# A change to a kernel

A Trainium2 kernel in Tile for eight cores. Each change is traced through the code before it is run; then its result is given, and at the end why.

## The inputs

From the reference program:

~~~python
D_MODEL = 1024
BATCH = 1
SEQ = 1024
DEPTH = 1
HEAD_DIM = 64
N_HEADS_DIL = 8
N_HEADS_FOX = 8
D_DIL = N_HEADS_DIL * HEAD_DIM
D_FOX = N_HEADS_FOX * HEAD_DIM
D_MIX = D_DIL + D_FOX
D_IN = 3 * D_DIL + 3 * D_FOX + N_HEADS_FOX
DILATED_BRANCHES = ((128, 1), (512, 4), (2048, 16))
SEG = 128
BLOCK_Q = 128
N_BUCKETS = 32
MAX_DISTANCE = 2048
N_GROUPS = 4
EXPERTS_PER_GROUP = 8
N_EXPERTS = N_GROUPS * EXPERTS_PER_GROUP
TOP_K_IN_GROUP = 2
D_EXPERT = 256
EPS = 1e-6
SCALE = HEAD_DIM ** -0.5
NEG_INF = -1e30
kernel_name = "hymba_dilated_fox_hmoe_layer"
_drawn_inputs = setup_float32
def setup_float32(seed: int = 0) -> dict:
    key = jax.random.key(0)
    ks = jax.random.split(key, 20)
    f32 = jnp.float32
    nrm = lambda k, shape, s: jax.random.normal(k, shape, f32) * s
    return {
        "x": nrm(ks[0], (BATCH, SEQ, D_MODEL), 1.0),
        "w_in": nrm(ks[1], (DEPTH, D_MODEL, D_IN), D_MODEL ** -0.5),
        "b_forget": 2.0 + nrm(ks[2], (DEPTH, N_HEADS_FOX), 0.5),
        "attn_norm": 1.0 + nrm(ks[3], (DEPTH, D_MODEL), 0.02),
        "out_norm_dil": 1.0 + nrm(ks[4], (DEPTH, D_DIL), 0.02),
        "out_norm_fox": 1.0 + nrm(ks[5], (DEPTH, D_FOX), 0.02),
        "w_out": nrm(ks[6], (DEPTH, D_MIX, D_MODEL), D_MIX ** -0.5),
        "ffn_norm": 1.0 + nrm(ks[7], (DEPTH, D_MODEL), 0.02),
        "w_router_group": nrm(ks[8], (DEPTH, D_MODEL, N_GROUPS), D_MODEL ** -0.5),
        "b_router_group": nrm(ks[9], (DEPTH, N_GROUPS), 0.01),
        "w_router_expert": nrm(ks[10], (DEPTH, D_MODEL, N_EXPERTS), D_MODEL ** -0.5),
        "b_router_expert": nrm(ks[11], (DEPTH, N_EXPERTS), 0.01),
        "w_expert_gate": nrm(ks[12], (DEPTH, N_EXPERTS, D_MODEL, D_EXPERT), D_MODEL ** -0.5),
        "w_expert_up": nrm(ks[13], (DEPTH, N_EXPERTS, D_MODEL, D_EXPERT), D_MODEL ** -0.5),
        "w_expert_down": nrm(ks[14], (DEPTH, N_EXPERTS, D_EXPERT, D_MODEL), D_EXPERT ** -0.5),
        "rel_bias": nrm(ks[15], (N_BUCKETS, N_HEADS_DIL), 0.5),
        "final_norm": 1.0 + nrm(ks[16], (D_MODEL,), 0.02),
    }
def setup_float32(seed=0):
    import zlib
    import numpy as np
    out = dict(_drawn_inputs(seed))
    spreads = {}
    factors = {'out_norm_dil': 3.134,
     'out_norm_fox': 3.173,
     'ffn_norm': 2.757,
     'b_router_group': 6.914,
     'b_router_expert': 4.002,
     'final_norm': 2.867}
    for name, (base, spread) in spreads.items():
        noise = np.random.default_rng([zlib.crc32(name.encode()), seed]).standard_normal(out[name].shape)
        drawn = base * np.exp(spread * noise) if base else spread * noise
        out[name] = __import__('jax').numpy.asarray(drawn.astype(out[name].dtype))
    for name, factor in factors.items():
        out[name] = (out[name] * factor).astype(out[name].dtype)
    return out
def setup_inputs():
    return {k: jnp.asarray(v).astype(jnp.bfloat16) for k, v in setup_float32(0).items()}
~~~

## The kernel

This version passes the check below. Parts that the changes do not touch are left out, as marked.

~~~python
import math
import numpy as np
import ml_dtypes
import concourse.bass as bass
from concourse.libnrt import PhysicalAddress, get_dma_mask_from_physical, logical_to_physical_core_id
from concourse import mybir
dt = mybir.dt
ALU = mybir.AluOpType
ACT = mybir.ActivationFunctionType
AX = mybir.AxisListType
BF, F16, F32, U32 = dt.bfloat16, dt.float16, dt.float32, dt.uint32
ALL = ("core_a", "core_b", "hbm")
GROUPS = [list(range(8))]
DBG = None
def input_shard_spec():
    return {}
def _bucket_tables():
    d = np.arange(-127, 1025)
    dc = np.maximum(d, 1).astype(np.float32)
    large = 16 + (np.log(dc / np.float32(16)) / np.float32(math.log(2048 / 16)) * np.float32(16)).astype(np.int32)
    bucket = np.where(d < 16, np.maximum(d, 0), np.minimum(large, 31))
    onehot = np.zeros((32, 1152), np.float32)
    onehot[bucket, np.arange(1152)] = 1.0
    onehot[:, d < 0] = 0.0
    cnt = ((d <= 128).astype(int) + ((d % 4 == 0) & (d <= 512)) + (d % 16 == 0)).astype(np.float64)
    logc = np.where((d >= 0) & (cnt > 0), np.log(np.maximum(cnt, 1)), -1e30).astype(np.float32)
    return onehot, logc[None, :]
def kernel(tc, ins, outs):
    nc = tc.nc
    pid = nc.partition_id()
    V, A, G, PE, SP = nc.vector, nc.scalar, nc.gpsimd, nc.tensor, nc.sync
    bf = ml_dtypes.bfloat16
    def dbg(name, ap):
        if DBG is not None and name in DBG:
            SP.dma_start(out=DBG[name], in_=ap)
# ... lines 36 to 40 left out
    iota_np = np.tile(np.arange(128, dtype=np.float32)[None, :], (128, 1))
# ... lines 42 to 54 left out
    before_d = nc.inline_tensor(before_np, name="before")
# ... lines 56 to 61 left out
    with (
        tc.sbuf_pool(name="per", bufs=1) as per,
        tc.tile_pool(name="dram", bufs=1, space=bass.MemoryType.DRAM) as dram,
    ):
        def P(shape, dtype, name, bufs=1):
            return per.tile(shape, dtype, name=name, tag=name, bufs=bufs)
        patt = tc.sbuf_pool(name="patt", bufs=1, side="right")
        at = patt.__enter__()
        pa = tc.sbuf_pool(name="pa", bufs=1)
        a = pa.__enter__()
        def T(shape, dtype, name, bufs=1):
            return a.tile(shape, dtype, name=name, tag=name, bufs=bufs)
# ... lines 74 to 77 left out
        def load_w(eng, i, k0=0, k1=8):
            eng.dma_start(
                out=wraw[:, k0:k1, i * 64 : (i + 1) * 64],
                in_=w_in[0, k0 * 128 : k1 * 128, bass.ds(pid * 64 + offs[i], 64)].rearrange("(k p) c -> p k c", p=128),
            )
        def load_xT(hf, k0, nk):
            SP.dma_start_transpose(
                out=xT[:, k0 : k0 + nk, hf * 512 : (hf + 1) * 512],
                in_=x_in[0, hf * 512 : (hf + 1) * 512, k0 * 128 : (k0 + nk) * 128],
            )
# ... lines 88 to 121 left out
        iota, valsc, identh = ch[:, 0:128], ch[:, 128:224], ch[:, 224:352]
        tile0, tile3, iotam = ch[:, 352:384], ch[:, 384:392], ch[:, 392:520]
        QH, QL, KH, KL = (P([128, 1024], BF, n) for n in ("QH", "QL", "KH", "KL"))
        VR, VL = P([128, 8, 128], F16, "VR"), P([128, 8, 128], F16, "VL")
        W = P([128, 1024], F32, "W")
        NB = P([128, 1024], F32, "NB")
# ... lines 128 to 133 left out
        bv = dram.tile([1, 1152], F32, name="bv", tag="bv")
        Y = [dram.tile([384, 1024], BF, name=f"Y{e}", tag=f"Y{e}") for e in range(3)]
        H2 = dram.tile([1024, 1026], BF, name="H2", tag="H2")
# ... lines 137 to 140 left out
        def wprep(c0, c1, eng):
            for k in range(8):
                A.activation(out=whi[:, k, c0:c1], in_=wraw[:, k, c0:c1], func=ACT.Copy, scale=an[:, k : k + 1])
                eng.scalar_tensor_tensor(out=wlo[:, k, c0:c1], in0=wraw[:, k, c0:c1], scalar=an[:, k : k + 1], in1=whi[:, k, c0:c1], op0=ALU.mult, op1=ALU.subtract)
# ... lines 145 to 161 left out
        def acc():
            return pss.tile([128, 512], F32, name="s", tag="s")
        def bank(pool, name):
            return pool.tile([128, 512], F32, name=name, tag=name)
# ... lines 166 to 181 left out
        def qkproj(hf):
            sl = slice(hf * 512, (hf + 1) * 512)
            pp = [acc(), acc()]
            for k in range(8):
                for c in range(2):
                    for j, w in enumerate([whi, wlo]):
                        PE.matmul(pp[c][:], w[:, k, c * 128 : (c + 1) * 128], xT[:, k, sl], start=(k == 0 and j == 0), stop=(k == 7 and j == 1))
            return pp
        def qkout(hf, pp):
            sl = slice(hf * 512, (hf + 1) * 512)
            rb_ = rbc[:, hf * 4 : hf * 4 + 4].rearrange("p r c -> p (r c)")
            t32 = [T([128, 512], F32, f"t32{c}") for c in range(2)]
            for c in range(2):
                V.scalar_tensor_tensor(out=t32[c][:], in0=pp[c][:], scalar=0.125 if c == 0 else 1.0, in1=rb_, op0=ALU.mult, op1=ALU.mult)
            for c, H in enumerate([QH, KH]):
                A.copy(H[:, sl], t32[c][:])
            for c, (H, L) in enumerate([(QH, QL), (KH, KL)]):
                (V if hf == 0 else G).tensor_tensor(out=L[:, sl], in0=t32[c][:], in1=H[:, sl], op=ALU.subtract)
        def vproj(tp):
            ps = pspt.tile([128, 2, 256], F32, name="pt", tag="pt")
            for u in range(2):
                t = tp * 2 + u
                for k in range(8):
                    for j, w in enumerate([whi, wlo]):
                        PE.matmul(ps[:, u, 0:129], xT[:, k, t * 128 : (t + 1) * 128], w[:, k, 256:385], start=(k == 0 and j == 0), stop=(k == 7 and j == 1))
            return ps
        def vout(tp, ps):
            for u in range(2):
                t = tp * 2 + u
                A.activation(out=VR[:, t, :], in_=ps[:, u, 0:128], func=ACT.Copy, scale=rstd[:, t, 0:1])
            for u in range(2):
                t = tp * 2 + u
                V.scalar_tensor_tensor(out=VL[:, t, :], in0=ps[:, u, 0:128], scalar=rstd[:, t, 0:1], in1=VR[:, t, :], op0=ALU.mult, op1=ALU.subtract)
            V.tensor_tensor(out=zf[:, tp * 2 : tp * 2 + 2], in0=ps[:, :, 128], in1=rstd[:, tp * 2 : tp * 2 + 2, 0], op=ALU.mult)
# ... lines 216 to 240 left out
        def biasvec():
            bvs = T([1, 1152], F32, "bvs")
            for c0 in range(0, 1152, 384):
                pb = bank(pso, "o")
                PE.matmul(pb[0:1, 0:384], rb[:], oh[:, c0 : c0 + 384], start=True, stop=True)
                V.tensor_tensor(out=bvs[:, c0 : c0 + 384], in0=pb[0:1, 0:384], in1=lc[:, c0 : c0 + 384], op=ALU.add)
            SP.dma_start(out=bv[:, :], in_=bvs[:])
            SP.dma_start(out=W[:], in_=bass.AP(bv.tensor, bv.offset, [[1, 128], [1, 1024]]))
        STEPS = [
# ... lines 250 to 252 left out
        def osum(h):
            if h not in opsum:
                opsum[h] = pso.tile([128, 8, 64], F32, name="o", tag="o")
            return opsum[h]
        bank_of, t_of, p_of, pt_of, ps_of, opsum = {}, {}, {}, {}, {}, {}
        def chunk(I, ci):
            n = (I + 1) * 128
            return (ci * 512, min(512, n - ci * 512)) if ci * 512 < n else None
        def s_mm(k, ci):
            work = [(h, I, chunk(I, ci)) for h, I in STEPS[k] if chunk(I, ci)]
            for h, I, _ in work:
                bank_of[h, I, ci] = acc()
            for j, (q_, k_) in enumerate([(QH, KH), (QL, KH), (QH, KL)]):
                for h, I, (c0, w) in work:
                    r = slice(h * 64, h * 64 + 64)
                    last = h == 1 and c0 + w == (I + 1) * 128
                    PE.matmul(bank_of[h, I, ci][:, 0:w], q_[r, I * 128 : (I + 1) * 128], k_[r, c0 : c0 + w], start=(j == 0), stop=(j == 2 and not last))
            for h, I, (c0, w) in work:
                if h == 1 and c0 + w == (I + 1) * 128:
                    PE.matmul(bank_of[h, I, ci][:, w - 128 : w], ident, mN, start=False, stop=True)
        def s_max(k, ci):
            for h, I in STEPS[k]:
# ... lines 275 to 277 left out
                if ci == 0:
                    t_of[h, I] = at.tile([128, 1024], F32, name=f"t{h}", tag=f"t{h}", bufs=2)
# ... lines 280 to 286 left out
        def s_exp(k):
            for h, I in STEPS[k]:
                n, ci = (I + 1) * 128, 1 if I >= 4 else 0
                p = p_of[h, I] = at.tile([128, 1024], F16, name=f"p{h}", tag=f"p{h}", bufs=3)
                A.activation(out=p[:, 0:n], in_=t_of[h, I][:, 0:n], func=ACT.Exp, scale=-1.0, bias=md[:, h, I, ci : ci + 1], accum_out=den[:, h, I : I + 1])
        def p_tr(h, I):
            pt = pt_of[h, I] = pspt.tile([128, 8, 128], F16, name="pt", tag="pt")
            for J in range(I + 1):
                PE.transpose(pt[:, J, :], p_of[h, I][:, J * 128 : (J + 1) * 128], identh)
        def p_ev(h, I):
            ps = ps_of[h, I] = at.tile([128, 8, 128], F16, name="pts", tag="pts", bufs=3)
            (A.copy if h == 1 and I >= 5 else V.tensor_copy)(ps[:, 0 : I + 1], pt_of[h, I][:, 0 : I + 1])
        def p_pv(h, I):
            o = osum(h)
            for J in range(I + 1):
                for v_ in (VR, VL):
                    PE.matmul(o[:, I, :], ps_of[h, I][:, J, :], v_[:, J, h * 64 : (h + 1) * 64], start=(J == 0 and v_ is VR), stop=(J == I and v_ is VL))
        def p_norm(h, I):
            for sl in {2: [slice(0, 3)], 5: [slice(5, 8)], 3: [slice(3, 5)]}.get(I, []):
                V.reciprocal(out=rden[:, h, sl], in_=den[:, h, sl])
                V.tensor_tensor(out=osend[h][:, sl], in0=opsum[h][:, sl], in1=rden[:, h, sl].unsqueeze(2).broadcast_to([128, sl.stop - sl.start, 64]), op=ALU.mult)
# ... lines 308 to 354 left out
        before = P([128, 8], BF, "before")
# ... lines 356 to 369 left out
        G.tensor_tensor(out=wrf[:], in0=wr[:], in1=fgc[:].unsqueeze(2).broadcast_to([128, 8, 36]), op=ALU.mult)
# ... lines 371 to 381 left out
        wo = at.tile([128, 8, 1024], BF, name="wo", tag="wo")
        G.tensor_copy(wo[0:1, 0, 0:1], KH[0:1, 0:1])
        SP.dma_start(out=wo[:], in_=ins["w_out"][0].rearrange("(k p) c -> p k c", p=128))
        wg = P([128, 4, 8, 256], BF, "wg")
        wu = P([128, 4, 8, 256], BF, "wu")
        wd = P([128, 4, 2, 1024], BF, "wd")
# ... lines 388 to 417 left out
        pa.__exit__(None, None, None)
        pb_ = tc.sbuf_pool(name="pb", bufs=1, reuse_waits="tile")
        b = pb_.__enter__()
        def B(shape, dtype, name, bufs=1):
            return b.tile(shape, dtype, name=name, tag=name, bufs=bufs)
        coll = tc.collective(replica_groups=GROUPS, shared_outs=[orecv[0][:], orecv[1][:]], sems=2)
        cc = coll.__enter__()
        V.tensor_scalar(out=padrow[:], in0=valsc[:, 0:1], scalar1=256.0, scalar2=None, op0=ALU.add)
        def send_o(h):
            inc_ = cc.remote_dma_broadcast_einops(orecv[h][:], osend[h][:], remote_sem=cc.sems[h], rearrange="R p S c -> S p R c")
            cc.wait_inc(cc.sems[h], inc_, acquire=[orecv[h][:]])
# ... lines 429 to 435 left out
        OH = [[B([128, 4, 128], BF, f"OH{h}{j}") for j in range(2)] for h in range(2)]
# ... lines 437 to 440 left out
        def m3():
            return bank(pso, "o")
        def tp3():
            return pspt.tile([128, 4, 128], F32, name="pt", tag="pt")
        if True:
            def osplit(h):
                of_ = orecv[h][:].rearrange("p r c -> p (r c)")
                for kk in range(0, 4, 2):
                    tp = tp3()
                    for k in range(kk, kk + 2):
                        PE.transpose(tp[:, k, :], of_[:, k * 128 : (k + 1) * 128], identf[:])
                    for k in range(kk, kk + 2):
                        A.activation(out=OH[h][0][:, k, :], in_=tp[:, k, :], func=ACT.Copy, scale=g2[:, h, k : k + 1])
                    for k in range(kk, kk + 2):
                        V.scalar_tensor_tensor(out=OH[h][1][:, k, :], in0=tp[:, k, :], scalar=g2[:, h, k : k + 1], in1=OH[h][0][:, k, :], op0=ALU.mult, op1=ALU.subtract)
            def onorm(h):
                junk3 = B([128, 8, 64], BF, "junk3", bufs=2)
                A.activation(out=junk3[:], in_=orecv[h][:], func=ACT.Square, accum_out=ssq3[:, h : h + 1])
                G.tensor_scalar(out=ssq3[:, h : h + 1], in0=ssq3[:, h : h + 1], scalar1=1.0 / 512, scalar2=eps_c, op0=ALU.mult, op1=ALU.add)
                G.tensor_tensor(out=rst3[:, h : h + 1], in0=ssq3[:, h : h + 1], in1=nhalf[:, 0:1], op=ALU.pow)
            def oproj(h, c, j):
                for k in range(4):
                    PE.matmul(yps[h][c][:], OH[h][j][:, k, :], wo[:, h * 4 + k, c * 512 : (c + 1) * 512], start=(j == 0 and k == 0), stop=(j == 1 and k == 3))
            def resid(c):
                cs = slice(c * 512, (c + 1) * 512)
                V.scalar_tensor_tensor(out=x1a[:, cs], in0=yps[0][c][:], scalar=rst3[:, 0:1], in1=xo[:, cs], op0=ALU.mult, op1=ALU.add)
            for e in range(3):
                SP.dma_start(out=Y[e][0:256, :].rearrange("(b p) c -> p b c", p=128), in_=zt[:].unsqueeze(1).broadcast_to([128, 2, 1024]))
            h2 = [B([128, 512], BF, f"h2{c}") for c in range(2)]
            msk = B([128, 8, 4], BF, "msk")
            cwl = B([128, 8, 4], F32, "cwl")
            mall = B([128, 8, 32], BF, "mall")
            coll = tc.collective(replica_groups=GROUPS, shared_outs=[H2[:, :], msk[:], cwl[:], mall[:]], sems=6)
            cc = coll.__enter__()
            inch = []
# ... lines 476 to 489 left out
            for c in range(2):
                cs = slice(c * 512, (c + 1) * 512)
                V.scalar_tensor_tensor(out=x1[:, cs], in0=yps[1][c][:], scalar=rst3[:, 1:2], in1=x1a[:, cs], op0=ALU.mult, op1=ALU.add)
                V.tensor_tensor(out=h2[c][:], in0=x1[:, cs], in1=fgb[:, cs], op=ALU.mult)
                inch.append(cc.remote_dma_broadcast_einops(H2[:, cs], h2[c][:], remote_sem=cc.sems[c], repeat="R p c -> S (R p) c"))
                junk4 = B([128, 512], BF, "junk4", bufs=2)
                tp = tp3()
                for k in range(4):
                    PE.transpose(tp[:, k, :], x1[:, (c * 4 + k) * 128 : (c * 4 + k + 1) * 128], identf[:])
                if c == 0:
                    oproj(1, 1, 1)
                A.activation(out=junk4[:], in_=x1[:, cs], func=ACT.Square, accum_out=ssq3[:, 2 + c : 3 + c])
                A.copy(x1T[:, c * 4 : c * 4 + 4], tp[:])
                if c == 0:
                    G.tensor_scalar(out=ssq3[:, 4:5], in0=ssq3[:, 2:3], scalar1=1.0 / 1024, scalar2=eps_c, op0=ALU.mult, op1=ALU.add)
# ... lines 505 to 518 left out
            sc = B([128, 16], F32, "sc")
            V.reduce_max(out=sc[:, 0:1], in_=lg[:, 0:4], axis=AX.X)
            V.tensor_scalar(out=sc[:, 1:2], in0=sc[:, 0:1], scalar1=-1.0, scalar2=None, op0=ALU.mult)
            ge = B([128, 4], F32, "ge")
            A.activation(out=ge[:], in_=lg[:, 0:4], func=ACT.Exp, bias=sc[:, 1:2], accum_out=sc[:, 2:3])
            pen = B([128, 4], F32, "pen")
            V.tensor_scalar(out=pen[:], in0=lg[:, 0:4], scalar1=sc[:, 0:1], scalar2=-1e30, op0=ALU.is_lt, op1=ALU.mult)
            sel = B([128, 4, 8], F32, "sel")
            V.tensor_tensor(out=sel[:], in0=lg[:, 4:36].rearrange("p (g e) -> p g e", g=4), in1=pen[:].unsqueeze(2).broadcast_to([128, 4, 8]), op=ALU.add)
            selv = sel[:].rearrange("p g e -> p (g e)")
            top = B([128, 8], F32, "top")
# ... lines 530 to 534 left out
            ee = B([128, 32], F32, "ee")
            A.activation(out=ee[:], in_=selv, func=ACT.Exp, bias=sc[:, 3:4])
            warm = B([128, 1], F32, "warm")
            A.activation(out=warm[:], in_=ee[:, 0:1], func=ACT.Silu)
            cw = B([128, 32], F32, "cw")
            V.scalar_tensor_tensor(out=cw[:], in0=selv, scalar=top[:, 1:2], in1=ee[:], op0=ALU.is_ge, op1=ALU.mult, accum_out=sc[:, 4:5])
# ... lines 541 to 544 left out
            incc = cc.remote_dma_broadcast_einops(cwl[:], cw[:], remote_sem=cc.sems[2], rearrange="R t (S e) -> S t R e")
            inca = cc.remote_dma_broadcast_einops(mall[:], smask[:], remote_sem=cc.sems[5], repeat="R p e -> S p R e")
            cc.wait_inc(cc.sems[0], inch[0], acquire=[H2[:, 0:512]])
            cc.wait_inc(cc.sems[1], inch[1], acquire=[H2[:, 512:1024]])
            cc.wait_inc(cc.sems[4], incr, acquire=[H2[:, 1024:1026]])
            cc.wait_inc(cc.sems[3], incm, acquire=[msk[:]])
            cc.wait_inc(cc.sems[2], incc, acquire=[cwl[:]])
            cc.wait_inc(cc.sems[5], inca, acquire=[mall[:]])
            coll.__exit__(None, None, None)
            manual = tc.manual_schedule(engines={mybir.EngineType.PE, mybir.EngineType.DVE, mybir.EngineType.Activation, mybir.EngineType.Pool})
            manual.__enter__()
            pp = m3()
            mflat = msk[:].rearrange("p t e -> p (t e)")
            PE.matmul(pp[:, 0:32], striu, mflat, start=True, stop=False)
            for t in range(7):
                PE.matmul(
                    pp[:, 4 * (t + 1) : 32].rearrange("p (t e) -> p t e", e=4), onesb,
                    msk[:, t, :].unsqueeze(1).broadcast_to([128, 7 - t, 4]), start=False, stop=(t == 6),
                )
            PE.matmul(pp[:, 32:64], striu, mflat, start=True, stop=True)
            V.scalar_tensor_tensor(out=pos[:], in0=mflat, scalar=-2048.0, in1=pp[:, 0:32], op0=ALU.mult, op1=ALU.add)
            pq = B([128, 32], F16, "pq")
            V.tensor_copy(pq[:], pp[:, 32:64])
            V.tensor_scalar(
                out=pos2[:].rearrange("p (e t) b -> p t e b", e=4), in0=pos[:].rearrange("p (t e) -> p t e", e=4).unsqueeze(3).broadcast_to([128, 8, 4, 2]),
                scalar1=2048.0, scalar2=None, op0=ALU.add,
            )
        for p in reversed(psum):
            p.__exit__(None, None, None)
        patt.__exit__(None, None, None)
        pc_ = tc.sbuf_pool(name="pc", bufs=1, reuse_waits="tile")
        b = pc_.__enter__()
        with (
            tc.psum_pool(name="ptx", bufs=2) as ptx,
            tc.psum_pool(name="pgu", bufs=2) as pgu,
            tc.psum_pool(name="pyd", bufs=3) as pyd,
            tc.psum_pool(name="pz", bufs=1) as pz,
        ):
            def tx32():
                return ptx.tile([128, 512], F32, name="tpx", tag="tpx")
            def tx():
                return tx32()[:].bitcast(BF).rearrange("p (k t) -> p k t", t=128)
            perm = B([128, 2, 128], BF, "perm")
            yperm = B([128, 2, 1024], BF, "yperm")
            idv = B([128, 4, 3], F32, "idv")
            ib = B([128, 4], F32, "ib")
            xr = B([128, 4], F32, "xr")
            gi = [B([128, 1], U32, f"gi{e}") for e in range(4)]
            si = [B([128, 1], U32, f"si{e}") for e in range(4)]
            xg, ohs, own, xt, slot_ps = [None] * 4, [None] * 4, [None] * 4, [None] * 4, [None]
            for e in range(4):
                oneh = ohs[e] = B([128, 8, 128], F16, f"oneh{e}")
                V.tensor_tensor(
                    out=oneh[:].rearrange("p t (a b) -> p t a b", b=2),
                    in0=iota.rearrange("p (a b) -> p a b", b=2).unsqueeze(1).broadcast_to([128, 8, 64, 2]),
                    in1=pos2[:, e * 8 : e * 8 + 8].unsqueeze(2).broadcast_to([128, 8, 64, 2]), op=ALU.is_equal,
                )
                pi = pgu.tile([128, 512], F32, name="pi", tag="pg")
                for t in range(8):
                    PE.matmul(pi[:, 0:1], oneh[:, t, :], valsc.rearrange("p (t e v) -> p t e v", t=8, e=4)[:, t, e, 0:1], start=(t == 0), stop=(t == 7))
                V.tensor_copy(gi[e][:], pi[:, 0:1])
                xg[e] = B([128, 1026], BF, f"xg{e}")
                G.indirect_dma_start(out=xg[e][:], out_offset=None, in_=H2[:, :], in_offset=bass.IndirectOffsetOnAxis(ap=gi[e][:, 0:1], axis=0))
            def slots():
                V.tensor_copy(vals[:, :, :, 2], cwl[:])
                q_ = pq[:].rearrange("p (t e) -> p t e", e=4)
                V.tensor_scalar(out=vals[:, :, :, 1], in0=q_, scalar1=31.5, scalar2=None, op0=ALU.is_lt)
                q3, hi3 = B([128, 8], F16, "q3"), B([128, 8], F16, "hi3")
                V.tensor_scalar(out=hi3[:], in0=q_[:, :, 3], scalar1=15.5, scalar2=112.0, op0=ALU.is_gt, op1=ALU.mult)
                V.tensor_tensor(out=q3[:], in0=q_[:, :, 3], in1=tile3, op=ALU.add)
                V.tensor_tensor(out=vals[:, :, 3, 0], in0=q3[:], in1=hi3[:], op=ALU.add)
                V.tensor_tensor(out=pq[:], in0=pq[:], in1=tile0, op=ALU.add)
                V.tensor_tensor(out=vals[:, :, 0:3, 0], in0=q_[:, :, 0:3], in1=vals[:, :, 0:3, 1], op=ALU.mult)
            def slots_pe():
                slot_ps[0] = pi = pgu.tile([128, 512], F32, name="pi", tag="pg")
                for e in range(4):
                    for t in range(8):
                        PE.matmul(pi[:, e * 3 : e * 3 + 3], ohs[e][:, t, :], vals[:, t, e, :], start=(t == 0), stop=(t == 7))
            def slots_a():
                pi = slot_ps[0]
                V.tensor_copy(idv[:].rearrange("p e v -> p (e v)"), pi[:, 0:12])
            def slots_b():
                V.tensor_scalar(out=ib[:], in0=idv[:, :, 1], scalar1=-1.0, scalar2=1.0, op0=ALU.mult, op1=ALU.add)
                V.scalar_tensor_tensor(out=ib[:], in0=ib[:], scalar=padrow[:, 0:1], in1=idv[:, :, 0], op0=ALU.mult, op1=ALU.add)
                for e in range(3):
                    V.tensor_copy(si[e][:], ib[:, e : e + 1])
                for a_ in range(2):
                    V.tensor_scalar(out=perm[:, a_, :], in0=iota, scalar1=float(128 * a_), scalar2=ib[:, 3:4], op0=ALU.add, op1=ALU.is_equal)
            def ranks():
                po = pgu.tile([128, 512], F32, name="pi", tag="pg")
                PE.matmul(po[:, 0:32], striu, smask[:], start=True, stop=True)
                qo = B([128, 32], F32, "qo")
                V.tensor_copy(qo[:], po[:, 0:32])
                qm = B([128, 32, 2], F16, "qm")
                V.scalar_tensor_tensor(
                    out=qm[:], in0=smask[:].unsqueeze(2).broadcast_to([128, 32, 2]), scalar=-256.0,
                    in1=qo[:].unsqueeze(2).broadcast_to([128, 32, 2]), op0=ALU.mult, op1=ALU.add,
                )
                return qo, qm
            def spill(qo):
                mw = B([128, 8, 32], BF, "mw")
                G.tensor_tensor(out=mw[:], in0=mall[:], in1=before[:].unsqueeze(2).broadcast_to([128, 8, 32]), op=ALU.mult)
                po = pgu.tile([128, 512], F32, name="pi", tag="pg")
                for t in range(8):
                    PE.matmul(po[:, 0:32], onesb, mw[:, t, :], start=(t == 0), stop=(t == 7))
                ov = B([128, 32], BF, "ov")
                gpos = B([128, 32], F32, "gpos")
                V.tensor_tensor(out=gpos[:], in0=po[:, 0:32], in1=qo[:], op=ALU.add)
                V.tensor_scalar(out=ov[:], in0=gpos[:], scalar1=127.5, scalar2=None, op0=ALU.is_gt)
                V.scalar_tensor_tensor(out=ov[:], in0=qo[:], scalar=31.5, in1=ov[:], op0=ALU.is_gt, op1=ALU.max)
                V.tensor_tensor(out=ov[:], in0=ov[:], in1=smask[:], op=ALU.mult)
                pn = pgu.tile([128, 512], F32, name="pi", tag="pg")
                PE.matmul(pn[0:1, 0:32], onesb[:, 0:1], ov[:], start=True, stop=True)
                flag = B([1, 32], F32, "flag")
                V.tensor_scalar(out=flag[:], in0=pn[0:1, 0:32], scalar1=1.0, scalar2=None, op0=ALU.min)
                nspill = B([1, 2], F32, "nspill")
                V.reduce_sum(out=nspill[:, 0:1], in_=flag[:], axis=AX.X)
                nsi = B([1, 1], mybir.dt.int32, "nsi")
                V.tensor_copy(nsi[:], nspill[:, 0:1])
                return ov, flag, nsi
            def xscale(e):
                V.tensor_tensor(out=xr[:, e : e + 1], in0=xg[e][:, 1024:1025], in1=xg[e][:, 1025:1026], op=ALU.add)
                V.tensor_scalar(out=xg[e][:, 0:1024], in0=xg[e][:, 0:1024], scalar1=xr[:, e : e + 1], scalar2=None, op0=ALU.mult)
            def xpose(e):
                tp = tx()
                for k in range(8):
                    PE.transpose(tp[:, k, :], xg[e][:, k * 128 : (k + 1) * 128], ident)
                xgT = B([128, 8, 128], BF, "xgT", bufs=2)
                V.tensor_copy(xgT[:, 0:5], tp[:, 0:5])
                A.copy(xgT[:, 5:8], tp[:, 5:8])
                return xgT
            def gateup(e, xgT):
                pg = pgu.tile([128, 512], F32, name="pg", tag="pg")[:].rearrange("p (a b) -> p a b", b=128)
                sg = B([128, 2, 128], F32, "sg", bufs=2)
                he = B([128, 2, 128], BF, "he", bufs=2)
                for c in range(2):
                    for q, wt in ((0, wg), (1, wu)):
                        for k in range(8):
                            PE.matmul(pg[:, q * 2 + c, :], wt[:, e, k, c * 128 : (c + 1) * 128], xgT[:, k, :], start=(k == 0), stop=(k == 7))
                    A.activation(out=sg[:, c], in_=pg[:, c, :], func=ACT.Silu)
                    V.tensor_tensor(out=he[:, c], in0=sg[:, c], in1=pg[:, 2 + c, :], op=ALU.mult)
                return he
            def down(e, he):
                ys = B([128, 1024], BF, "ys", bufs=2)
                for c in range(2):
                    yp = pyd.tile([128, 512], F32, name="yp", tag="yp")
                    for k in range(2):
                        PE.matmul(yp[:], he[:, k, :], wd[:, e, k, c * 512 : (c + 1) * 512], start=(k == 0), stop=(k == 1))
                    if c == 0:
                        A.activation(out=ys[:, 0:512], in_=yp[:], func=ACT.Copy, scale=idv[:, e, 2:3])
                    else:
                        V.tensor_scalar(out=ys[:, 512:1024], in0=yp[:], scalar1=idv[:, e, 2:3], scalar2=None, op0=ALU.mult)
                return ys
            def scatter(e, ys):
                G.indirect_dma_start(
                    out=Y[e][:, :], out_offset=bass.IndirectOffsetOnAxis(ap=si[e][:, 0:1], axis=0), in_=ys[:], in_offset=None, oob_is_err=True,
                )
                send(e)
            def send(e):
                i_ = cc.remote_dma_broadcast_einops(yr[e][:], Y[e][0:256, :], remote_sem=cc.sems[e], rearrange="R (S q) (j c) -> S (j q) R c", sizes={"j": 4})
                cc.wait_inc(cc.sems[e], i_, acquire=[yr[e][:]])
            def permute(e, ys):
                for a_ in range(2):
                    for c in range(2):
                        yp = pyd.tile([128, 512], F32, name="yp", tag="yp") if a_ == 0 else tx32()
                        PE.matmul(yp[:], perm[:, a_, :], ys[:, c * 512 : (c + 1) * 512], start=True, stop=True)
                        if c == 0:
                            A.copy(yperm[:, a_, 0:512], yp[:])
                        else:
                            V.tensor_copy(yperm[:, a_, 512:1024], yp[:])
                i_ = 0
                for j in range(4):
                    i_ += cc.remote_dma_broadcast_einops(
                        yr[e][32 * j : 32 * j + 32], yperm[:, :, j * 256 : (j + 1) * 256], remote_sem=cc.sems[e], rearrange="R (S u) a c -> S (a u) R c",
                    )
                cc.wait_inc(cc.sems[e], i_, acquire=[yr[e][:]])
            def ownhot(e):
                own[e] = B([128, 8, 128], BF, f"own{e}")[:] if e < 2 else xg[e - 2][:, 0:1024].rearrange("p (x q) -> p x q", q=128)
                V.tensor_tensor(
                    out=own[e].rearrange("p x (a b) -> p x a b", b=2),
                    in0=iotam.rearrange("p (a b) -> p a b", b=2).unsqueeze(1).broadcast_to([128, 8, 64, 2]),
                    in1=qm[:].rearrange("p (x e) b -> p x e b", e=4)[:, :, e, :].unsqueeze(2).broadcast_to([128, 8, 64, 2]), op=ALU.is_equal,
                )
            def route(e):
                rp = tx()
                for R in range(8):
                    PE.transpose(rp[:, R, :], own[e][:, R, :], ident)
                A.copy(ohT[e][:, 0:4], rp[:, 0:4])
                A.copy(ohT[e][:, 4:8], rp[:, 4:8])
            def combine(e):
                for R in range(8):
                    for j in range(4):
                        r = slice(32 * j, 32 * j + 32)
                        PE.matmul(z[j][:, 0:256], ohT[e][r, R, :], yr[e][r, R, :], start=(e == 0 and R == 0), stop=(e == 3 and R == 7))
            def spilled(cnt, ov, flag):
                seq = B([1, 32], F32, "seq")
                V.tensor_tensor_scan(out=seq[:], data0=one32, data1=flag[:], initial=0.0, op0=ALU.mult, op1=ALU.add)
                V.tensor_tensor(out=seq[:], in0=seq[:], in1=flag[:], op=ALU.mult)
                pick = B([1, 32, 32], F32, "pick")
                V.tensor_tensor(
                    out=pick[:], in0=seq[:].unsqueeze(1).broadcast_to([1, 32, 32]),
                    in1=iota32[:, 1:33].unsqueeze(2).broadcast_to([1, 32, 32]), op=ALU.is_equal,
                )
                V.tensor_tensor(out=pick[:], in0=pick[:], in1=iota32[:, 0:32].unsqueeze(1).broadcast_to([1, 32, 32]), op=ALU.mult)
                lst = B([1, 32], F32, "lst")
                V.reduce_sum(out=lst[:], in_=pick[:], axis=AX.X)
                lsti = B([1, 32], mybir.dt.int32, "lsti")
                V.tensor_copy(lsti[:], lst[:])
                cwo = B([128, 32], F32, "cwo")
                V.tensor_tensor(out=cwo[:], in0=cw[:], in1=ov[:], op=ALU.mult)
                hb = of
                V.scalar_tensor_tensor(out=hb[:], in0=x1[:], scalar=rst3[:, 2:3], in1=fgb[:], op0=ALU.mult, op1=ALU.mult)
                tp = tx()
                for k in range(8):
                    PE.transpose(tp[:, k, :], hb[:, k * 128 : (k + 1) * 128], ident)
                hT = B([128, 8, 128], BF, "hT")
                V.tensor_copy(hT[:], tp)
                sg_, su_, sd_ = wg[:, 0], wu[:, 0], wd[:, 0]
                with tc.For_i(0, cnt, 1) as i:
                    ex = nc.values_load(lsti[0:1, bass.ds(i, 1)], min_val=0, max_val=31)
                    SP.dma_start(out=sg_, in_=ins["w_expert_gate"][0, bass.ds(ex, 1)].rearrange("o (k p) c -> p (o k) c", p=128))
                    SP.dma_start(out=su_, in_=ins["w_expert_up"][0, bass.ds(ex, 1)].rearrange("o (k p) c -> p (o k) c", p=128))
                    SP.dma_start(out=sd_, in_=ins["w_expert_down"][0, bass.ds(ex, 1)].rearrange("o (k p) c -> p (o k) c", p=128))
                    wcol = B([128, 1], F32, "wcol")
                    V.tensor_copy(wcol[:], cwo[:, bass.ds(ex, 1)])
                    pg = pgu.tile([128, 512], F32, name="pg", tag="pg")[:].rearrange("p (a b) -> p a b", b=128)
                    sg = B([128, 2, 128], F32, "ssg")
                    he = B([128, 2, 128], BF, "she")
                    for c in range(2):
                        for q, wt in ((0, sg_), (1, su_)):
                            for k in range(8):
                                PE.matmul(pg[:, q * 2 + c, :], wt[:, k, c * 128 : (c + 1) * 128], hT[:, k, :], start=(k == 0), stop=(k == 7))
                        A.activation(out=sg[:, c], in_=pg[:, c, :], func=ACT.Silu)
                        V.tensor_tensor(out=he[:, c], in0=sg[:, c], in1=pg[:, 2 + c, :], op=ALU.mult)
                    for c in range(2):
                        yp = pyd.tile([128, 512], F32, name="yp", tag="yp")
                        for k in range(2):
                            PE.matmul(yp[:], he[:, k, :], sd_[:, k, c * 512 : (c + 1) * 512], start=(k == 0), stop=(k == 1))
                        cs = slice(c * 512, (c + 1) * 512)
                        V.scalar_tensor_tensor(out=x1[:, cs], in0=yp[:], scalar=wcol[:, 0:1], in1=x1[:, cs], op0=ALU.mult, op1=ALU.add)
            yr = [B([128, 8, 256], BF, f"yr{e}") for e in range(4)]
            ohT = [B([128, 8, 128], BF, f"ohT{e}") for e in range(4)]
            fin = B([128, 8, 1024], BF, "fin")
            x2 = x1a
            of = B([128, 1024], BF, "of")
            ssq5 = B([128, 8], F32, "ssq5")
            r5 = B([128, 1], F32, "r5")
            coll = tc.collective(replica_groups=GROUPS, shared_outs=[t_[:] for t_ in yr] + [fin[:]], sems=8)
            cc = coll.__enter__()
            slots()
            qo, qm = ranks()
            ownhot(0)
            ownhot(1)
            route(0)
            route(1)
            slots_pe()
            for e in range(2):
                xscale(e)
                if e == 0:
                    slots_a()
                xt[e] = xpose(e)
            slots_b()
            he = [None] * 4
            he[0] = gateup(0, xt[0])
            for e in range(3):
                if e + 2 < 4:
                    xscale(e + 2)
                    xt[e + 2] = xpose(e + 2)
                if e == 1:
                    ownhot(2)
                if e == 2:
                    ownhot(3)
                he[e + 1] = gateup(e + 1, xt[e + 1])
                scatter(e, down(e, he[e]))
                if e == 1:
                    ov, flag, nsi = spill(qo)
            lasty = down(3, he[3])
            route(2)
            route(3)
            permute(3, lasty)
            cnt = nc.values_load(nsi[0:1, 0:1], min_val=0, max_val=32)
            with tc.If(cnt > 0):
                spilled(cnt, ov, flag)
            z = [pool.tile([128, 512], F32, name=tag, tag=tag) for pool, tag in ((pgu, "pg"), (pgu, "pg"), (pyd, "yp"), (pz, "fl"))]
            for e in range(3):
                combine(e)
                fl = tx32()
                for _ in range(2):
                    PE.matmul(fl[:], lasty[:, 0:128], lasty[:, 0:512], start=True, stop=True)
            combine(3)
            for c in range(4):
                cs = slice(c * 256, (c + 1) * 256)
                V.tensor_tensor(out=x2[:, cs], in0=z[c][:, 0:256], in1=x1[:, cs], op=ALU.add)
                junk5 = B([128, 256], BF, "junk5", bufs=2)
                A.activation(out=junk5[:], in_=x2[:, cs], func=ACT.Square, accum_out=ssq5[:, c : c + 1])
            for c in range(4):
                cs = slice(c * 256, (c + 1) * 256)
                if c == 0:
                    V.tensor_scalar(out=ssq5[:, 4:5], in0=ssq5[:, 0:1], scalar1=1.0 / 1024, scalar2=eps_c, op0=ALU.mult, op1=ALU.add)
                else:
                    V.scalar_tensor_tensor(out=ssq5[:, 4 + c : 5 + c], in0=ssq5[:, c : c + 1], scalar=1.0 / 1024, in1=ssq5[:, 3 + c : 4 + c], op0=ALU.mult, op1=ALU.add)
                if c in (0, 3):
                    cs = slice(c // 3 * 256, c // 3 * 256 + 256)
                    V.tensor_tensor(out=x2[:, cs], in0=x2[:, cs], in1=ngb[:, cs], op=ALU.mult)
            G.tensor_tensor(out=r5[:], in0=ssq5[:, 7:8], in1=nhalf[:, 0:1], op=ALU.pow)
            for c in range(4):
                cs = slice(c * 256, (c + 1) * 256)
                if c == 0:
                    V.tensor_scalar(out=of[:, cs], in0=x2[:, cs], scalar1=r5[:, 0:1], scalar2=None, op0=ALU.mult)
                elif c == 1:
                    A.activation(out=of[:, cs], in_=x2[:, cs], func=ACT.Copy, scale=r5[:, 0:1])
                else:
                    V.scalar_tensor_tensor(out=of[:, cs], in0=x2[:, cs], scalar=r5[:, 0:1], in1=ngb[:, cs], op0=ALU.mult, op1=ALU.mult)
            manual.__exit__(None, None, None)
            out_v = outs[0][0].rearrange("(r p) c -> p r c", p=128)
            for arm in tc.SwitchCoreId([mybir.EngineType.Pool, mybir.EngineType.SP]):
                rank = arm.logical % 8
                to = logical_to_physical_core_id(arm.logical - rank, arm.node_id_4, trn_type="TRN2")
# ... lines 863 to 865 left out
                for c in range(4):
                    cs = slice(c * 256, (c + 1) * 256)
                    cc.remote_dma(
                        fin[:, rank, cs], of[:, cs], remote_sem=cc.sems[4 + c], pid=to_pa.pnc, routing_id=to_pa.rid,
                        dma_engine_mask=sum(1 << q for q in queues),
                    )
                if rank == 0:
                    for c in range(4):
                        cs = slice(c * 256, (c + 1) * 256)
                        cc.wait_inc(cc.sems[4 + c], 64, acquire=[fin[:, :, cs]])
                        SP.dma_start(out=out_v[:, :, cs], in_=fin[:, :, cs])
            coll.__exit__(None, None, None)
        pc_.__exit__(None, None, None)
        pb_.__exit__(None, None, None)
~~~

## The check

Each version is built for the chip and then run in the instruction-level simulator with its race detector on. The run must end, and the outputs must be finite and agree with the reference within bounds. A version can fail by a data race, a semaphore race, a deadlock, NaN or inf, wrong values, a read of memory that it has not written, or a refusal by the build. The simulator fills memory that was never written with NaN and refuses most reads of bytes that still belong to an earlier tile. Tile gives a tile its slot at its first write; tiles of one tag take their slots in the order in which the code first writes them, while other ready work may be reordered; a deadlock over slots is found when the kernel is built.

## Change 1, to the kernel above

~~~diff
--- before.py
+++ after.py
@@ -591,18 +591,20 @@
             xr = B([128, 4], F32, "xr")
             gi = [B([128, 1], U32, f"gi{e}") for e in range(4)]
             si = [B([128, 1], U32, f"si{e}") for e in range(4)]
-            xg, ohs, own, xt, slot_ps = [None] * 4, [None] * 4, [None] * 4, [None] * 4, [None]
-            for e in range(4):
-                oneh = ohs[e] = B([128, 8, 128], F16, f"oneh{e}")
+            gu, he, xt_ps, rt_ps, ys, yd = {}, {}, {}, {}, {}, {}
+            xg, ohs, own, xt, id_ps, slot_ps = [None] * 4, [None] * 4, [None] * 4, [None] * 4, [None] * 4, [None]
+            def slothot(e):
+                ohs[e] = B([128, 8, 128], F16, f"oneh{e}")
                 V.tensor_tensor(
-                    out=oneh[:].rearrange("p t (a b) -> p t a b", b=2),
+                    out=ohs[e][:].rearrange("p t (a b) -> p t a b", b=2),
                     in0=iota.rearrange("p (a b) -> p a b", b=2).unsqueeze(1).broadcast_to([128, 8, 64, 2]),
                     in1=pos2[:, e * 8 : e * 8 + 8].unsqueeze(2).broadcast_to([128, 8, 64, 2]), op=ALU.is_equal,
                 )
-                pi = pgu.tile([128, 512], F32, name="pi", tag="pg")
+                id_ps[e] = pi = pgu.tile([128, 512], F32, name="pi", tag="pg")
                 for t in range(8):
-                    PE.matmul(pi[:, 0:1], oneh[:, t, :], valsc.rearrange("p (t e v) -> p t e v", t=8, e=4)[:, t, e, 0:1], start=(t == 0), stop=(t == 7))
-                V.tensor_copy(gi[e][:], pi[:, 0:1])
+                    PE.matmul(pi[:, 0:1], ohs[e][:, t, :], valsc.rearrange("p (t e v) -> p t e v", t=8, e=4)[:, t, e, 0:1], start=(t == 0), stop=(t == 7))
+            def gather(e):
+                V.tensor_copy(gi[e][:], id_ps[e][:, 0:1])
                 xg[e] = B([128, 1026], BF, f"xg{e}")
                 G.indirect_dma_start(out=xg[e][:], out_offset=None, in_=H2[:, :], in_offset=bass.IndirectOffsetOnAxis(ap=gi[e][:, 0:1], axis=0))
             def slots():
@@ -641,73 +643,74 @@
                     in1=qo[:].unsqueeze(2).broadcast_to([128, 32, 2]), op0=ALU.mult, op1=ALU.add,
                 )
                 return qo, qm
-            def spill(qo):
-                mw = B([128, 8, 32], BF, "mw")
-                G.tensor_tensor(out=mw[:], in0=mall[:], in1=before[:].unsqueeze(2).broadcast_to([128, 8, 32]), op=ALU.mult)
-                po = pgu.tile([128, 512], F32, name="pi", tag="pg")
+            mw = B([128, 8, 32], BF, "mw")
+            gpos = B([128, 32], F32, "gpos")
+            ov = B([128, 32], BF, "ov")
+            flag = B([1, 32], F32, "flag")
+            nspill = B([1, 2], F32, "nspill")
+            nsi = B([1, 1], mybir.dt.int32, "nsi")
+            def spill():
+                po = pz.tile([128, 512], F32, name="fl", tag="fl")
                 for t in range(8):
                     PE.matmul(po[:, 0:32], onesb, mw[:, t, :], start=(t == 0), stop=(t == 7))
-                ov = B([128, 32], BF, "ov")
-                gpos = B([128, 32], F32, "gpos")
+                yield
                 V.tensor_tensor(out=gpos[:], in0=po[:, 0:32], in1=qo[:], op=ALU.add)
                 V.tensor_scalar(out=ov[:], in0=gpos[:], scalar1=127.5, scalar2=None, op0=ALU.is_gt)
                 V.scalar_tensor_tensor(out=ov[:], in0=qo[:], scalar=31.5, in1=ov[:], op0=ALU.is_gt, op1=ALU.max)
                 V.tensor_tensor(out=ov[:], in0=ov[:], in1=smask[:], op=ALU.mult)
-                pn = pgu.tile([128, 512], F32, name="pi", tag="pg")
+                yield
+                pn = pz.tile([128, 512], F32, name="fl", tag="fl")
                 PE.matmul(pn[0:1, 0:32], onesb[:, 0:1], ov[:], start=True, stop=True)
-                flag = B([1, 32], F32, "flag")
+                yield
                 V.tensor_scalar(out=flag[:], in0=pn[0:1, 0:32], scalar1=1.0, scalar2=None, op0=ALU.min)
-                nspill = B([1, 2], F32, "nspill")
                 V.reduce_sum(out=nspill[:, 0:1], in_=flag[:], axis=AX.X)
-                nsi = B([1, 1], mybir.dt.int32, "nsi")
                 V.tensor_copy(nsi[:], nspill[:, 0:1])
-                return ov, flag, nsi
+                yield
             def xscale(e):
                 V.tensor_tensor(out=xr[:, e : e + 1], in0=xg[e][:, 1024:1025], in1=xg[e][:, 1025:1026], op=ALU.add)
                 V.tensor_scalar(out=xg[e][:, 0:1024], in0=xg[e][:, 0:1024], scalar1=xr[:, e : e + 1], scalar2=None, op0=ALU.mult)
             def xpose(e):
-                tp = tx()
+                xt_ps[e] = tp = tx()
                 for k in range(8):
                     PE.transpose(tp[:, k, :], xg[e][:, k * 128 : (k + 1) * 128], ident)
-                xgT = B([128, 8, 128], BF, "xgT", bufs=2)
-                V.tensor_copy(xgT[:, 0:5], tp[:, 0:5])
-                A.copy(xgT[:, 5:8], tp[:, 5:8])
-                return xgT
-            def gateup(e, xgT):
-                pg = pgu.tile([128, 512], F32, name="pg", tag="pg")[:].rearrange("p (a b) -> p a b", b=128)
-                sg = B([128, 2, 128], F32, "sg", bufs=2)
-                he = B([128, 2, 128], BF, "he", bufs=2)
+            def xevac(e):
+                xt[e] = B([128, 8, 128], BF, "xgT", bufs=2)
+                V.tensor_copy(xt[e][:, 0:5], xt_ps[e][:, 0:5])
+                A.copy(xt[e][:, 5:8], xt_ps[e][:, 5:8])
+            def gateup(e):
+                gu[e] = pgu.tile([128, 512], F32, name="pg", tag="pg")
+                for q, wt in ((0, wg), (1, wu)):
+                    for c in range(2):
+                        cs = slice(q * 256 + c * 128, q * 256 + c * 128 + 128)
+                        for k in range(8):
+                            PE.matmul(gu[e][:, cs], wt[:, e, k, c * 128 : (c + 1) * 128], xt[e][:, k, :], start=(k == 0), stop=(k == 7))
+            def act(e):
+                sg = B([128, 256], F32, "sg", bufs=2)
+                he[e] = B([128, 2, 128], BF, "he", bufs=2)
+                A.activation(out=sg[:], in_=gu[e][:, 0:256], func=ACT.Silu)
+                V.tensor_tensor(out=he[e][:].rearrange("p k t -> p (k t)"), in0=sg[:], in1=gu[e][:, 256:512], op=ALU.mult)
+            def down(e):
                 for c in range(2):
-                    for q, wt in ((0, wg), (1, wu)):
-                        for k in range(8):
-                            PE.matmul(pg[:, q * 2 + c, :], wt[:, e, k, c * 128 : (c + 1) * 128], xgT[:, k, :], start=(k == 0), stop=(k == 7))
-                    A.activation(out=sg[:, c], in_=pg[:, c, :], func=ACT.Silu)
-                    V.tensor_tensor(out=he[:, c], in0=sg[:, c], in1=pg[:, 2 + c, :], op=ALU.mult)
-                return he
-            def down(e, he):
-                ys = B([128, 1024], BF, "ys", bufs=2)
-                for c in range(2):
-                    yp = pyd.tile([128, 512], F32, name="yp", tag="yp")
+                    yd[e, c] = yp = pyd.tile([128, 512], F32, name="yp", tag="yp")
                     for k in range(2):
-                        PE.matmul(yp[:], he[:, k, :], wd[:, e, k, c * 512 : (c + 1) * 512], start=(k == 0), stop=(k == 1))
-                    if c == 0:
-                        A.activation(out=ys[:, 0:512], in_=yp[:], func=ACT.Copy, scale=idv[:, e, 2:3])
-                    else:
-                        V.tensor_scalar(out=ys[:, 512:1024], in0=yp[:], scalar1=idv[:, e, 2:3], scalar2=None, op0=ALU.mult)
-                return ys
-            def scatter(e, ys):
+                        PE.matmul(yp[:], he[e][:, k, :], wd[:, e, k, c * 512 : (c + 1) * 512], start=(k == 0), stop=(k == 1))
+            def yevac(e):
+                ys[e] = B([128, 1024], BF, "ys", bufs=2)
+                A.activation(out=ys[e][:, 0:512], in_=yd[e, 0][:], func=ACT.Copy, scale=idv[:, e, 2:3])
+                V.tensor_scalar(out=ys[e][:, 512:1024], in0=yd[e, 1][:], scalar1=idv[:, e, 2:3], scalar2=None, op0=ALU.mult)
+            def scatter(e):
                 G.indirect_dma_start(
-                    out=Y[e][:, :], out_offset=bass.IndirectOffsetOnAxis(ap=si[e][:, 0:1], axis=0), in_=ys[:], in_offset=None, oob_is_err=True,
+                    out=Y[e][:, :], out_offset=bass.IndirectOffsetOnAxis(ap=si[e][:, 0:1], axis=0), in_=ys[e][:], in_offset=None, oob_is_err=True,
                 )
                 send(e)
             def send(e):
                 i_ = cc.remote_dma_broadcast_einops(yr[e][:], Y[e][0:256, :], remote_sem=cc.sems[e], rearrange="R (S q) (j c) -> S (j q) R c", sizes={"j": 4})
                 cc.wait_inc(cc.sems[e], i_, acquire=[yr[e][:]])
-            def permute(e, ys):
+            def permute(e):
                 for a_ in range(2):
                     for c in range(2):
                         yp = pyd.tile([128, 512], F32, name="yp", tag="yp") if a_ == 0 else tx32()
-                        PE.matmul(yp[:], perm[:, a_, :], ys[:, c * 512 : (c + 1) * 512], start=True, stop=True)
+                        PE.matmul(yp[:], perm[:, a_, :], ys[e][:, c * 512 : (c + 1) * 512], start=True, stop=True)
                         if c == 0:
                             A.copy(yperm[:, a_, 0:512], yp[:])
                         else:
@@ -726,9 +729,11 @@
                     in1=qm[:].rearrange("p (x e) b -> p x e b", e=4)[:, :, e, :].unsqueeze(2).broadcast_to([128, 8, 64, 2]), op=ALU.is_equal,
                 )
             def route(e):
-                rp = tx()
+                rt_ps[e] = rp = tx()
                 for R in range(8):
                     PE.transpose(rp[:, R, :], own[e][:, R, :], ident)
+            def revac(e):
+                rp = rt_ps[e]
                 A.copy(ohT[e][:, 0:4], rp[:, 0:4])
                 A.copy(ohT[e][:, 4:8], rp[:, 4:8])
             def combine(e):
@@ -791,37 +796,70 @@
             r5 = B([128, 1], F32, "r5")
             coll = tc.collective(replica_groups=GROUPS, shared_outs=[t_[:] for t_ in yr] + [fin[:]], sems=8)
             cc = coll.__enter__()
+            G.tensor_tensor(out=mw[:], in0=mall[:], in1=before[:].unsqueeze(2).broadcast_to([128, 8, 32]), op=ALU.mult)
+            slothot(0)
+            slothot(1)
+            gather(0)
+            slothot(2)
+            gather(1)
+            slothot(3)
+            gather(2)
+            qo, qm = ranks()
+            gather(3)
             slots()
-            qo, qm = ranks()
+            slots_pe()
             ownhot(0)
+            route(0)
+            revac(0)
+            xscale(0)
+            xpose(0)
+            slots_a()
+            sp = spill()
+            next(sp)
+            xscale(1)
+            xpose(1)
+            xevac(0)
+            gateup(0)
+            xevac(1)
+            xscale(2)
+            xpose(2)
+            slots_b()
             ownhot(1)
-            route(0)
             route(1)
-            slots_pe()
-            for e in range(2):
-                xscale(e)
-                if e == 0:
-                    slots_a()
-                xt[e] = xpose(e)
-            slots_b()
-            he = [None] * 4
-            he[0] = gateup(0, xt[0])
-            for e in range(3):
-                if e + 2 < 4:
-                    xscale(e + 2)
-                    xt[e + 2] = xpose(e + 2)
-                if e == 1:
-                    ownhot(2)
-                if e == 2:
-                    ownhot(3)
-                he[e + 1] = gateup(e + 1, xt[e + 1])
-                scatter(e, down(e, he[e]))
-                if e == 1:
-                    ov, flag, nsi = spill(qo)
-            lasty = down(3, he[3])
+            gateup(1)
+            act(0)
+            xevac(2)
+            revac(1)
+            down(0)
+            xscale(3)
+            xpose(3)
+            act(1)
+            yevac(0)
+            scatter(0)
+            gateup(2)
+            xevac(3)
+            next(sp)
+            down(1)
+            ownhot(2)
+            act(2)
+            yevac(1)
+            scatter(1)
+            next(sp)
+            gateup(3)
+            next(sp)
+            down(2)
+            ownhot(3)
+            act(3)
+            yevac(2)
+            scatter(2)
             route(2)
+            down(3)
             route(3)
-            permute(3, lasty)
+            yevac(3)
+            lasty = ys[3]
+            permute(3)
+            revac(2)
+            revac(3)
             cnt = nc.values_load(nsi[0:1, 0:1], min_val=0, max_val=32)
             with tc.If(cnt > 0):
                 spilled(cnt, ov, flag)
~~~

### Trace

1. The diff, in order.
   - The gather loop is split into `slothot(e)` (compare on DVE, eight matmuls into tag "pg") and `gather(e)` (copy to `gi`, indirect DMA into `xg[e]`). New dicts are `gu, he, xt_ps, rt_ps, ys, yd` and list `id_ps`.
   - `spill` becomes a generator with four yields. Its tiles `mw, gpos, ov, flag, nspill, nsi` move out, and its PSUM moves from "pg" to `pz` tag "fl".
   - `xpose` loses its evacuation to `xevac`, and `gateup` loses its to `act`. Activation and product now cover [128,256] at once.
   - `down` loses its evacuation to `yevac`; `scatter` and `permute` read `ys[e]`.
   - `route` loses its two `A.copy` lines to `revac`.
   - The driver is rewritten as one hand-written sequence.

2. Banks and order. The pools hold ptx 2, pgu 2, pyd 3, pz 1, eight banks, unchanged. The region runs from `manual.__enter__()` over PE, DVE, Activation and Pool to `manual.__exit__`, so these four engines take the written order. The Trainium skill's PSUM page says that ScalarE and VectorE queues are strict FIFO and that matmuls start and complete in program order. A tile waiting for a slot must therefore have the last reader of one of the tiles that hold its tag's slots earlier on that reader's queue, or at least not behind something that needs the new tile.

3. Tag "pg", two slots. Writers in order: slothot(0) slot 0, slothot(1) slot 1, slothot(2), slothot(3), `ranks`, `slots_pe`, gateup(0) to gateup(3).
   - gather(0) precedes slothot(2); gather(1) precedes slothot(3); gather(2) precedes `ranks`, whose own copy to `qo` follows at once.
   - gather(3) precedes `slots_pe`, so its slot is freed in time.
   - gateup(0) takes the slot that gather(3) freed; gateup(1) takes that of `slots_pe`, read by `slots_a` earlier.
   - gateup(2) needs act(0), gateup(3) needs act(1); both are earlier. Each holder is released before its successor.

4. Can `slots_pe` read `vals` or `ohs` too soon? `slots()` writes `vals` on DVE just before, and all four `slothot` calls have filled `ohs`. `ranks` reads `smask`, written before the region. The order exchange of `slots` and `ranks` shares no tile. Closed by those lines.

5. Tag "fl", one slot. First `next(sp)` writes `po`; second reads it in `gpos`, and makes `ov`; third writes `pn`; fourth reads it. `po` is released by the second step before `pn` in the third. `qo` is bound before the first `next`. Four `next` calls occur, so `nsi` is written before `values_load`. `z[3]` takes the slot afterwards. `mw` is written by Pool from SBUF operands at the head of the driver, before the matmuls.

6. Tag "yp", three slots. down(0) takes 0 and 1. down(1) takes 2 and 0, after yevac(0). down(2) takes 1 and 2, after yevac(1). down(3) takes 0 and 1, after yevac(2). permute's first half takes 2 and 0, after yevac(3). No holder outlives its turn.

7. SBUF tags with two slots.
   - "xgT": xevac(2) follows gateup(0), xevac(3) follows gateup(1).
   - "he": act(2) follows down(0), act(3) follows down(1).
   - "ys": yevac(2) follows scatter(0), yevac(3) follows scatter(1).
   - `own[2]` reuses `xg[0]` after xpose(0), and `own[3]` reuses `xg[1]` after xpose(1). Tile's dependency tracking orders these writes after the reads.

8. Numbers and operands. `gu[e]` has gate c at columns 128c and up c at 256+128c, the same block layout as the old `q * 2 + c`. Each accumulation group finishes its eight matmuls before the next group's start in the same bank, so a clear of written-bits costs nothing. The product has one PSUM input (`gu`) and one SBUF input (`sg`). `si`, `idv` and `perm` are ready before scatter(0), yevac(0) and permute(3). No wrong value appears here.

9. Tag "tpx", two slots, S0 and S1, the place where route's copies moved.
   - route(0) S0, freed by revac(0). xpose(0) S1.
   - xpose(1) S0. xevac(0) frees S1, xevac(1) frees S0.
   - xpose(2) S1, route(1) S0; xevac(2) and revac(1) free them.
   - xpose(3) S1, freed by xevac(3).
   - route(2) takes one slot; route(3) takes the other. Neither is evacuated yet.
   The two slots are both held when `permute(3)` begins.

10. Does `permute(3)` need this tag? Its line is `yp = pyd.tile(...) if a_ == 0 else tx32()`. For `a_` = 0 the two tiles are "yp" and pass. For `a_` = 1, c = 0, `tx32()` asks for a third live tile of "tpx". Its first write is `PE.matmul(yp[:], perm[:, a_, :], ...)`, so PE needs route(2)'s or route(3)'s tile released.

11. Who releases route(2)'s tile? Only `A.copy(ohT[e][:, 0:4], rp[:, 0:4])` and its sibling, in `revac(2)`. The driver writes `permute(3)`, then `revac(2)`, then `revac(3)`. On Activation the order is thus: `A.copy(yperm[:, 0, 0:512], yp[:])`, `A.copy(yperm[:, 1, 0:512], yp[:])`, then revac(2).
    The second of these reads the tile that PE cannot write yet. PE waits for revac(2); revac(2) stands behind a copy that waits for PE. The cycle is closed.

12. Can something open it? Before the change, `route` contained its copies, so route(2) and route(3) left both slots free for permute. Now no other reader of `rp` exists, and the third tile cannot borrow a pgu or pyd bank since the tag is fixed. Only a reordering of Activation that lifts revac(2) or revac(3) above permute's second copy would open it, and Activation is among the engines named in `manual_schedule`.

13. Weighing. Tags "pg", "yp", "fl", "xgT", "he" and "ys" close. The "tpx" tag does not: three tiles are wanted from two slots, with the releasing copies behind the blocked copy on Activation. This depends on no timing and would be met when slots are assigned at the build, before any simulated run. The forecast is a deadlock over slots; the remaining doubt is how strictly the named engines keep the written order.

Verdict before the run: it deadlocks (chance of passing: 8 in 100).

### Result

The version deadlocked.

~~~text
concourse.bass_interp.DeadlockException: Deadlock detected!
Tile tpx_1753 (needed by I-1754, InstMatmult from kernel.py::713) is waiting for a slot of tag 'tpx' (without tag= or offset=, a tile's tag is its name) of pool 'ptx' (bufs=2); all of that tag's slots are held by tpx_1720, tpx_1735.
If the tiles on a line above must be live at the same time, raise bufs= for their tag or give some of them another tag.
Core 0, ins I-1755, InstTensorCopy from kernel.py::715 deadlocked waiting for instruction I-1754, InstMatmult from kernel.py::713 to complete in instruction I-1755
Core 0, ins I-1757, InstMatmult from kernel.py::713 deadlocked waiting for instruction I-1754, InstMatmult from kernel.py::713 to start in instruction I-1757
Core 0, ins I-1758, InstTensorCopy from kernel.py::717 deadlocked waiting for instruction I-1757, InstMatmult from kernel.py::713 to complete in instruction I-1758
Core 0, ins I-1758, InstTensorCopy from kernel.py::717 deadlocked waiting for instruction I-1754, InstMatmult from kernel.py::713 to start in instruction I-1758
Core 0, ins I-1759, InstRemoteDMABroadcastHostgenTriggerAnt from kernel.py::720 deadlocked waiting for instruction I-1755, InstTensorCopy from kernel.py::715 to complete in instruction I-1759
Core 0, ins I-1760, InstRemoteDMABroadcastHostgenTriggerAnt from kernel.py::720 deadlocked waiting for instruction I-1755, InstTensorCopy from kernel.py::715 to complete in instruction I-1760
Core 0, ins I-1760, InstRemoteDMABroadcastHostgenTriggerAnt from kernel.py::720 deadlocked waiting for instruction I-1759, InstRemoteDMABroadcastHostgenTriggerAnt from kernel.py::720 to start in instruction I-1760
Core 0, ins I-1761, InstRemoteDMABroadcastHostgenTriggerAnt from kernel.py::720 deadlocked waiting for instruction I-1758, InstTensorCopy from kernel.py::717 to complete in instruction I-1761
[cut]
~~~

## Trying a fix

Steps 9 to 11 found this fault. tpx_1753 is the `tx32()` tile of `permute(3)` first written by I-1754; holders tpx_1720 and tpx_1735 are the tiles of `route(2)` and `route(3)`. Both `revac` calls must precede `permute(3)`, which takes both slots.

~~~diff
--- before.py
+++ after.py
@@ -858,7 +858,7 @@
             yevac(3)
             lasty = ys[3]
-            permute(3)
             revac(2)
             revac(3)
+            permute(3)
             cnt = nc.values_load(nsi[0:1, 0:1], min_val=0, max_val=32)
             with tc.If(cnt > 0):
~~~

Activation now copies both route tiles after `yevac(3)` and before its copies in `permute(3)`. Their inputs come from transposes already earlier on PE, so both "tpx" slots are released without waiting for permute. The third and fourth tiles then have one slot each. No tile or byte is added. The other tags close as recounted, and the later `spilled` and `fl` tiles follow released holders. The remaining risk is a race or wrong value that the deadlock kept from being reached. Chance of passing: 88 in 100.

The patched version passed the check.

The pass confirms that the releasing copies, placed before `permute(3)`, open the cycle; the patched version was not run on a chip. The patch cures the fault and keeps the split. "Both `revac` calls must precede" is too strong: with `revac(2)` alone moved, `permute`'s first 'tpx' tile gets its slot, and its Activation copy frees one for the next. Given up: `permute`'s Activation copies now stand behind the four route copies.

## Why change 1 failed

The deciding rule: as the check's text and the message have it, a tile's first write waits for a slot of its tag while all of that tag's slots are held; where every holder's release is written later on an in-order engine, behind work that needs the new tile, none comes. Before the change `route` held its own `A.copy` lines, so both of its banks had their releasing copies written before `permute`.

On a chip. The build stops while the instructions are being ordered, so no program exists and nothing reaches a chip.

The trace in hindsight. The forecast was right. Steps 9 to 11 decided it, and they hold. Recounts agree: eight banks, four `next(sp)` calls, and three 'yp' slots in the order of step 6; the patched version's pass bears these out for the check. Steps 2, 11 and 12 rest on `manual_schedule` keeping the written order, whose definition is not printed. The message agrees with it for PE, since I-1757 waits for I-1754 "to start", but both are first writes of 'tpx' tiles, whose order is kept in any case; the printed part does not show Activation. The result settles step 13's doubt about how strictly that order is kept, as far as this deadlock needs it.

To carry over. When PSUM evacuation is split from the producing step in a hand-ordered schedule, count the live tiles of each tag at every new request. Where no slot is free, check that the last uses that release one of them do not stand, on any in-order engine, behind work that waits for that request, directly or through another engine.
